# A change to a kernel

A Trainium2 kernel in raw Bass. Each change is traced through the code before it is run; then its result is given, and at the end why.

## The inputs

From the reference program:

~~~python
D_MODEL = 1024
BATCH = 1
SEQ = 256
DEPTH = 1
CHUNK = 64
N_LEFT_CHUNKS = 8
BAND = (N_LEFT_CHUNKS + 1) * CHUNK
ATT_HEADS = 8
HEAD_DIM = 64
ATT_WIDTH = ATT_HEADS * HEAD_DIM
MAX_REL = 128
SGU_BLOCK = 128
SGU_GROUPS = 8
SGU_WIDTH = 512
SGU_GROUP_DIM = SGU_WIDTH // SGU_GROUPS
IN_WIDTH = 3 * ATT_WIDTH + 2 * SGU_WIDTH
N_BRANCHES = 2
N_EXPERTS = 32
TOP_K = 4
D_EXPERT = D_MODEL
SWIGLU_LIMIT = 7.0
SWIGLU_ALPHA = 1.702
EXPERT_BLOCK = 256
N_MOD = 6
EPS = 1e-6
kernel_name = "hybrid_chunk_attn_gmlp_moe_block"
_drawn_inputs = setup_inputs
def setup_inputs(seed: int = 0) -> dict:
    key = jax.random.key(seed)
    ks = jax.random.split(key, 26)
    L, D = DEPTH, D_MODEL
    def nrm(k, shape, scale):
        return jax.random.normal(k, shape, jnp.float32) * scale
    return {
        "x": nrm(ks[0], (BATCH, SEQ, D), 1.0),
        "c": nrm(ks[1], (BATCH, D), 1.0),
        "w_ada": nrm(ks[2], (L, D, N_MOD * D), D ** -0.5),
        "b_ada": nrm(ks[3], (L, N_MOD * D), 0.02),
        "g_pre_mix": 1.0 + nrm(ks[4], (L, D), 0.05),
        "g_post_mix": 1.0 + nrm(ks[5], (L, D), 0.05),
        "w_in": nrm(ks[6], (L, D, IN_WIDTH), D ** -0.5),
        "rel_bias": nrm(ks[7], (L, ATT_HEADS, 2 * MAX_REL + 1), 0.5),
        "sgu_ln_g": 1.0 + nrm(ks[8], (L, SGU_WIDTH), 0.05),
        "sgu_ln_b": nrm(ks[9], (L, SGU_WIDTH), 0.02),
        "w_spatial": nrm(ks[10], (L, SGU_GROUPS, SGU_BLOCK, SGU_BLOCK), 0.5 * SGU_BLOCK ** -0.5),
        "b_spatial": 1.0 + nrm(ks[11], (L, SGU_GROUPS, SGU_BLOCK), 0.1),
        "w_branch_a": nrm(ks[12], (L, ATT_WIDTH, D), ATT_WIDTH ** -0.5),
        "w_branch_b": nrm(ks[13], (L, SGU_WIDTH, D), SGU_WIDTH ** -0.5),
        "w_gate": nrm(ks[14], (L, D, N_BRANCHES * D), D ** -0.5),
        "b_gate": nrm(ks[15], (L, N_BRANCHES * D), 0.02),
        "w_out": nrm(ks[16], (L, D, D), D ** -0.5),
        "g_pre_ffn": 1.0 + nrm(ks[17], (L, D), 0.05),
        "g_post_ffn": 1.0 + nrm(ks[18], (L, D), 0.05),
        "w_router": nrm(ks[19], (L, D, N_EXPERTS), D ** -0.5),
        "b_router": nrm(ks[20], (L, N_EXPERTS), 0.01),
        "w_gate_up": nrm(ks[21], (L, N_EXPERTS, D, 2 * D_EXPERT), D ** -0.5),
        "b_gate_up": nrm(ks[22], (L, N_EXPERTS, 2 * D_EXPERT), 0.02),
        "w_down": nrm(ks[23], (L, N_EXPERTS, D_EXPERT, D), D_EXPERT ** -0.5),
        "b_down": nrm(ks[24], (L, N_EXPERTS, D), 0.02),
    }
def setup_inputs(seed=0):
    import zlib
    import numpy as np
    out = dict(_drawn_inputs(seed))
    spreads = {}
    factors = {'b_gate': 4.127, 'b_gate_up': 6.096, 'b_down': 8.0, 'sgu_ln_g': 3.2, 'sgu_ln_b': 3.494}
    for name, (base, spread) in spreads.items():
        noise = np.random.default_rng([zlib.crc32(name.encode()), seed]).standard_normal(out[name].shape)
        drawn = base * np.exp(spread * noise) if base else spread * noise
        out[name] = __import__('jax').numpy.asarray(drawn.astype(out[name].dtype))
    for name, factor in factors.items():
        out[name] = (out[name] * factor).astype(out[name].dtype)
    return out
~~~

## The kernel

This version passes the check below. Parts that the changes do not touch are left out, as marked.

~~~python
from contextlib import ExitStack
import concourse.bass as bass
from concourse import mybir
ALU = mybir.AluOpType
ACT = mybir.ActivationFunctionType
F32 = mybir.dt.float32
I32 = mybir.dt.int32
BF16 = mybir.dt.bfloat16
AX = mybir.AxisListType
P = 128
TOK, D = 256, 1024
TT = TOK // P
KD = D // P
AW = 512
KA = AW // P
HEADS, HD = 8, 64
NREL = 257
GROUPS = 8
# ... lines 19 to 29 stand in the diff
PAGE = 4096
RING = 5
PAGES = [("dve", "ada", 0, 0), ("dve", "ada", 0, 1), ("dve", "ada", 1, 0), ("dve", "ada", 1, 1)]
for _n, _name in enumerate(("q", "k", "v", "vv")):
    PAGES += [("pe", _name, 0, 0), ("dve", "ada", _n + 2, 0), ("dve", "ada", _n + 2, 1)]
# ... lines 35 to 37 left out
def page_of(name, part=0, half=0):
    return [n for n, pg in enumerate(PAGES) if pg[1:] == (name, part, half)][0]
# ... lines 40 to 48 left out
def block_program(nc, x, c, w_ada, b_ada, g_pre_mix, g_post_mix, w_in, rel_rev, sgu_ln_g, sgu_ln_b,
                  w_spatial, b_spatial, w_branch_a, w_branch_b, w_gate, b_gate, w_out, g_pre_ffn,
                  g_post_ffn, w_router, b_router, w_gate_up, b_gate_up, w_down, b_down, out):
    with ExitStack() as ctx:
        def sb(name, shape, dt=F32):
            return ctx.enter_context(nc.sbuf_tensor(name, shape, dt))
        def psum(name, shape):
            return ctx.enter_context(nc.psum_tensor(name, shape, F32))
        def sem(name):
            return ctx.enter_context(nc.semaphore(name))
# ... lines 59 to 81 left out
        scale = part(at8 + 9216, D)
        gain1 = part(at8 + 10240, D)
        yaT = part(at8 + 11264, KA * TOK).rearrange("p (m t) -> p m t", m=KA)
        squares = part(at8 + 6144, D)
        bm = part(at8 + 4096, D)[0:NMOD, :]
        cb_rows = part(at8 + 5120, P)[0:KD + 2 * KD, :]
        gu_w = [part(b * 4 * PAGE, 4 * PAGE).rearrange("p (k s f) -> p k s f", k=KD, s=2) for b in range(2)]
        dlo_w = [page(8 + b).rearrange("p (k d) -> p k d", k=4) for b in range(2)]
        dhi_w = page(10).rearrange("p (k d) -> p k d", k=4)
        x1_back = page(0, TT * D).rearrange("p (t d) -> p t d", t=TT)
        y_out = page(1, TT * D).rearrange("p (t d) -> p t d", t=TT)
        bd_back = page(2, D)[0:NEXP, :]
        h_sb = sb("h_sb", [P, TT, D])
# ... lines 95 to 107 stand in the diff
        ln_b = work[:, 1664:1664 + AW]
# ... lines 109 to 133 stand in the diff
        cb_col = small[:, 16:40]
        c_col = small[:, 16:24]
        bg_col = small[:, 24:40]
        ssq = small[:, 40:52]
        rms = small[:, 52:60]
# ... lines 139 to 152 left out
        UP, TOKS, TURN = (0, 1), 2, 3
        pp = psum("pp", [P, 4, 512])
        po = psum("po", [P, 4, 512])
        bias_rows = nc.dram_tensor("bias_rows", [HEADS, P, BW], F32)
        x1_dram = nc.dram_tensor("x1_dram", [P, TT, D], F32)
        s_page = [sem(f"s_page{i}") for i in range(RING)]
        s_dve_page = sem("s_dve_page")
        s_x, s_c, s_ws, s_bm = sem("s_x"), sem("s_c"), sem("s_ws"), sem("s_bm")
        s_ln, s_bs, s_wr = sem("s_ln"), sem("s_bs"), sem("s_wr")
        s_brow, s_bfill, s_brows, s_bias, s_bmask = (sem("s_brow"), sem("s_bfill"), sem("s_brows"),
                                                     sem("s_bias"), sem("s_bmask"))
        s_gain = [sem(f"s_gain{i}") for i in range(4)]
        s_const, s_pool = sem("s_const"), sem("s_pool")
        s_cT, s_csig, s_cact = sem("s_cT"), sem("s_csig"), sem("s_cact")
        s_adasum, s_mod_a, s_mod_v = sem("s_adasum"), sem("s_mod_a"), sem("s_mod_v")
        s_wsm = sem("s_wsm")
        s_ssx, s_scale, s_h = sem("s_ssx"), sem("s_scale"), sem("s_h")
        s_proj, s_projev = sem("s_proj"), sem("s_projev")
        s_mv, s_lnsq, s_lnn, s_lng, s_lnd = sem("s_mv"), sem("s_lnsq"), sem("s_lnn"), sem("s_lng"), sem("s_lnd")
        s_sgu, s_yb = sem("s_sgu"), sem("s_yb")
        s_score, s_soft, s_exp, s_prob = sem("s_score"), sem("s_soft"), sem("s_exp"), sem("s_prob")
        s_pT, s_pTev, s_pv, s_ya = sem("s_pT"), sem("s_pTev"), sem("s_pv"), sem("s_ya")
        s_br, s_mg, s_merged = sem("s_br"), sem("s_mg"), sem("s_merged")
        s_wo, s_sqh, s_ug, s_ssy = sem("s_wo"), sem("s_sqh"), sem("s_ug"), sem("s_ssy")
        s_x1, s_ssx1, s_h2 = sem("s_x1"), sem("s_ssx1"), sem("s_h2")
        s_spill, s_h2p, s_h2T, s_lg, s_ngm, s_ex = (sem("s_spill"), sem("s_h2p"), sem("s_h2T"), sem("s_lg"),
                                                    sem("s_ngm"), sem("s_ex"))
        s_chosen, s_rank, s_tabs, s_gT, s_gTev = (sem("s_chosen"), sem("s_rank"), sem("s_tabs"), sem("s_gT"),
                                                  sem("s_gTev"))
        s_dve = sem("s_dve")
        s_act = sem("s_act")
        s_gup = [[sem(f"s_gup{b}{i}") for i in range(4)] for b in range(2)]
        s_bgu = [sem(f"s_bgu{b}") for b in range(2)]
# ... lines 186 to 192 stand in the diff
        s_x1b, s_bdb, s_yo, s_out = sem("s_x1b"), sem("s_bdb"), sem("s_yo"), sem("s_out")
        ada_v = w_ada[0].rearrange("(k p) n -> p k n", p=P)
        in_v = w_in[0].rearrange("(k p) n -> p k n", p=P)
        gate_v = w_gate[0].rearrange("(k p) n -> p k n", p=P)
        ba_v = w_branch_a[0].rearrange("(k p) n -> p k n", p=P)
        bb_v = w_branch_b[0].rearrange("(k p) n -> p k n", p=P)
# ... lines 199 to 205 stand in the diff
            _, name, i, half = PAGES[n]
            if name == "ada":
                return ada_v[:, 4 * half:4 * half + 4, i * D:(i + 1) * D]
            if name == "gate":
                return gate_v[:, :, i * 512:(i + 1) * 512]
# ... lines 211 to 215 left out
        def page_k(n, k):
            cols = D if PAGES[n][1] in ("ada", "wo", "ba", "bb") else AW
# ... lines 218 to 225 left out
        def _(sp):
            def small_loads(n):
                if n == 0:
                    sp.dma_start(cb_rows[0:KD, :], c.rearrange("a (k p) -> (a k) p", p=P)).then_inc(s_c, 16)
                    sp.dma_start(cb_rows[KD:3 * KD, :], b_gate.rearrange("a (k p) -> (a k) p", p=P)).then_inc(s_c, 16)
                    sp.dma_start(bm, b_ada.rearrange("a (n d) -> (a n) d", d=D)).then_inc(s_bm, 16)
                if n == 2:
                    sp.dma_start(x_sb, x_v).then_inc(s_x, 16)
                if n == 3:
                    sp.dma_start(scale, g_pre_mix[0:1, :].to_broadcast([P, D])).then_inc(s_gain[0], 16)
                if n == 5:
                    sp.dma_start(ws, w_spatial[0].rearrange("g t s -> t g s")).then_inc(s_ws, 16)
                    sp.dma_start(brow[:, P - 1:BW], rel_rev[0]).then_inc(s_brow, 16)
                    sp.dma_start(gain1, g_post_mix[0:1, :].to_broadcast([P, D])).then_inc(s_gain[1], 16)
                if n == 7:
                    sp.dma_start(gain2[:], g_post_ffn[0:1, :].to_broadcast([P, D])).then_inc(s_gain[3], 16)
                    sp.dma_start(ln_g, sgu_ln_g[0:1, :].to_broadcast([P, AW])).then_inc(s_ln, 16)
                    sp.dma_start(ln_b, sgu_ln_b[0:1, :].to_broadcast([P, AW])).then_inc(s_ln, 16)
                    sp.dma_start(wr, w_router[0].rearrange("(k p) e -> p k e", p=P)).then_inc(s_wr, 16)
                    sp.dma_start(b_rt, b_router[0:1, :].to_broadcast([P, NEXP])).then_inc(s_wr, 16)
                    for r in range(2):
                        sp.dma_start(bsb[HD * r:HD * r + HD, :, :],
                                     bs_v[r:r + 1].to_broadcast([HD, KA, P])).then_inc(s_bs, 16)
            bs_v = b_spatial[0].rearrange("(m r) t -> r m t", r=2)
            for n in range(len(PAGES)):
                small_loads(n)
                if n >= RING:
                    page_free(sp, n - RING)
                src = page_src(n)
# ... lines 255 to 262 stand in the diff
            def load_dlo(slot, e):
                sp.dma_start(dlo_w[slot], dn_v[e, :, 0:4, :]).then_inc(s_dlo[slot], 16)
            def load_dhi(e):
                sp.dma_start(dhi_w, dn_v[e, :, 4:8, :]).then_inc(s_dhi, 16)
            load_bgu(0, 0)
# ... lines 268 to 278 left out
            sp.wait_ge(s_tabs, 1)
# ... lines 280 to 286 left out
            sp.wait_ge(s_y, total)
            load_dhi(1)
            with sp.Fori(0, NEXP // 2 - 1) as i:
                for slot in range(2):
                    e = i * 2 + (2 + slot)
                    total = sp.snap(done, min_val=1, max_val=NEXP * NBLK)
                    sp.wait_ge(s_gu, total * 2)
# ... lines 294 to 296 left out
                    sp.wait_ge(s_y, total)
                    load_dlo(slot, e)
                    total = count_blocks(i * 2 + (1 + slot))
                    sp.wait_ge(s_y, total)
# ... lines 301 to 304 left out
                sp.wait_ge(s_yo, t + 1)
                sp.dma_start(out_v[:, t, :], y_out[:, t, :]).then_inc(s_out, 16)
            sp.wait_ge(s_out, 16 * TT)
        @block.gpsimd
        def _(pool):
# ... lines 310 to 326 stand in the diff
            pool.dma_start(bias_rows[:, :, :],
                           brow.rearrange("h (a m) -> h a m", a=1).to_broadcast([HEADS, P, BW])).then_inc(s_brows, 16)
            pool.wait_ge(s_h, TT)
            pool.dma_start(scale, g_pre_ffn[0:1, :].to_broadcast([P, D])).then_inc(s_gain[2], 16)
            pool.wait_ge(s_brows, 16)
            window = bass.AP(bias_rows, P - 1, [[BW - 1, P], [P * BW, HEADS], [1, TOK]])
            pool.dma_start(bias, window).then_inc(s_bias, 16)
            pool.wait_ge(s_projev, 8)
            g.affine_select(out=wsT, in_=wsT, compare_op=ALU.is_ge, fill=0.0, base=0,
                            pattern=[[0, GROUPS], [1, P]], channel_multiplier=-1).then_inc(s_wsm, 1)
            pool.wait_ge(s_bias, 16)
            g.memset(bias[0:HD, :, TOK - HD:TOK], NEG).then_inc(s_bmask, 1)
            for t in range(TT):
                pool.wait_ge(s_lnn, t + 1)
                pool.wait_ge(s_ln, 32)
                g.tensor_tensor(vv[:, t, :], vv[:, t, :], ln_g, ALU.mult).then_inc(s_lng, 1)
                pool.wait_ge(s_lng, t + 1)
                g.tensor_tensor(vv[:, t, :], vv[:, t, :], ln_b, ALU.add).then_inc(s_lnd, 1)
            for m in range(KD):
                pool.wait_ge(s_mg, m + 1)
                g.tensor_tensor(mergedT[:, m, :], gates[:, m, :], gates[:, KD + m, :],
                                ALU.add).then_inc(s_merged, 1)
# ... lines 349 to 353 left out
        def _(act):
            a = nc.scalar
            act.wait_ge(s_cact, 1)
            a.activation(c_sig, c_col, ACT.Sigmoid).then_inc(s_csig, 1)
            act.wait_ge(s_x, 16)
# ... lines 359 to 365 stand in the diff
            bank = 0
            def evac(dst, func, n_banks=1, **kw):
                nonlocal bank
                act.wait_ge(s_proj, bank + 1)
                a.activation(dst, pp[:, bank % 4, :], func, **kw).then_inc(s_projev, 1)
# ... lines 371 to 373 left out
            for t in range(TT):
                for q in range(2):
                    act.wait_ge(s_proj, bank + 1)
                    a.copy(hT[:, 4 * q:4 * q + 4, t * P:(t + 1) * P],
                           pp[:, bank % 4, :].rearrange("p (k t) -> p k t", k=4)).then_inc(s_projev, 1)
# ... lines 379 to 387 left out
            a.copy(shift, po[:, 0:2, :].rearrange("p b n -> p (b n)")).then_inc(s_mod_a, 1)
# ... lines 389 to 403 left out
            for h in range(HEADS):
                for i in range(2):
# ... lines 406 to 408 left out
                    ins = a.activation(gates[:, m, :], pp[:, bank % 4, i * TOK:(i + 1) * TOK], ACT.Sigmoid,
                                       bias=bg_col[:, m:m + 1])
                ins.then_inc(s_projev, 1)
                bank += 1
                act.wait_ge(s_pT, h + 1)
                a.copy(probT, po[:, 2, 0:BW]).then_inc(s_pTev, 1)
# ... lines 415 to 417 left out
            for t in range(TT):
# ... lines 419 to 438 left out
                for q in range(2):
                    act.wait_ge(s_h2p, 2 * t + q + 1)
                    a.copy(h2T[:, 4 * q:4 * q + 4, t * P:(t + 1) * P],
                           pp[:, q, :].rearrange("p (k t) -> p k t", k=4)).then_inc(s_h2T, 1)
            act.wait_ge(s_ngm, 1)
            for t in range(TT):
                ins = a.activation(expo[:, t, :], logit[:, t, :], ACT.Exp, bias=r1[:, t:t + 1])
            ins.then_inc(s_ex, 1)
            a.preload_act_table(ACT.Sigmoid)
            item = act.alloc_register("act_item")
            act.reg_mov(item, 0)
            first_half = act.alloc_register("act_first_half")
            act.reg_mov(first_half, 1)
# ... lines 452 to 471 stand in the diff
            a.copy(gateT.rearrange("p t n -> p (t n)"), pp[0:NEXP, TOKS, 0:TOK]).then_inc(s_gTev, 1)
            for t in range(TT):
                act.wait_ge(s_fin, t + 1)
                a.activation(h_sb[:, t, 0:512], po[:, 2 * t, :], ACT.Square,
                             accum_out=ssq[:, 8 + 2 * t:9 + 2 * t]).then_inc(s_sqf, 1)
                act.wait_ge(s_uf, 2 * t + 1)
                a.activation(h_sb[:, t, 512:D], po[:, 2 * t + 1, :], ACT.Square,
                             accum_out=ssq[:, 9 + 2 * t:10 + 2 * t]).then_inc(s_sqf, 1)
                act.wait_ge(s_sqf, 2 * t + 1)
                a.activation(part_ms[:, 2 + t:3 + t], ssq[:, 8 + 2 * t:9 + 2 * t], ACT.Identity, scale=1.0 / D,
# ... lines 482 to 487 left out
        def _(dve):
            v = nc.vector
            chain = 0
            def link(ins):
                nonlocal chain
                chain += 1
                ins.then_inc(s_dve, 1)
                dve.wait_ge(s_dve, chain)
            dve.wait_ge(s_cT, 1)
            v.tensor_copy(cb_col, pp[:, 0, 0:3 * KD]).then_inc(s_cact, 1)
            dve.wait_ge(s_csig, 1)
            v.tensor_tensor(c_act, c_col, c_sig, ALU.mult).then_inc(s_cact, 1)
            dve.wait_ge(s_cact, 2)
            dve.wait_ge(s_bm, 16)
            def modulation(n):
                if n >= 2:
                    dve.wait_ge(s_adasum, n - 1)
                for half in range(2):
                    pg = page_of("ada", n, half)
                    page_landed(dve, pg)
                    for k in range(4):
# ... lines 509 to 514 left out
                        ins = v.scalar_tensor_tensor(out=acc[:, n % 2, :], in0=page_k(pg, k), scalar=c_act[:, kk:kk + 1],
# ... lines 516 to 518 left out
                        else:
                            ins.then_inc(s_dve_page, 1)
                            dve.wait_ge(s_dve_page, 2 * n + half + 1)
# ... lines 522 to 531 left out
            v.scalar_tensor_tensor(out=scale, in0=flat2(mod_bank(1)), scalar=1.0, in1=scale,
                                   op0=ALU.add, op1=ALU.mult).then_inc(s_scale, 1)
            dve.wait_ge(s_scale, 1)
            dve.wait_ge(s_mod_a, 1)
            for t in range(TT):
                link(v.scalar_tensor_tensor(out=h_sb[:, t, :], in0=x_sb[:, t, :], scalar=rstd[:, t:t + 1], in1=scale,
                                            op0=ALU.mult, op1=ALU.mult))
                v.tensor_tensor(h_sb[:, t, :], h_sb[:, t, :], shift, ALU.add).then_inc(s_h, 1)
# ... lines 540 to 542 left out
            v.tensor_tensor(gain1, gain1, flat2(mod_bank(2)), ALU.mult).then_inc(s_mod_v, 1)
# ... lines 544 to 547 left out
            v.scalar_tensor_tensor(out=scale, in0=flat2(mod_bank(4)), scalar=1.0, in1=scale,
                                   op0=ALU.add, op1=ALU.mult).then_inc(s_mod_v, 1)
# ... lines 550 to 552 left out
            v.tensor_tensor(gain2[:], gain2[:], flat2(mod_bank(5)), ALU.mult).then_inc(s_mod_v, 1)
# ... lines 554 to 559 left out
            for t in range(TT):
                v.tensor_scalar(vv[:, t, :], vv[:, t, :], meanvar[:, t, 0:1], rstd[:, 2 + t:3 + t],
                                ALU.subtract, ALU.mult).then_inc(s_lnn, 1)
# ... lines 563 to 572 left out
            def normalise(h):
# ... lines 574 to 576 left out
                v.tensor_scalar(prob[:, h % 2, P:BW], prob[:, h % 2, P:BW], prc[:, h % 2, 1:2], None,
                                ALU.mult).then_inc(s_prob, 1)
            def heads_out(m):
                dve.wait_ge(s_pv, 2 * m + 2)
                v.tensor_copy(yaT[:, m, :], po[:, 3, 0:TOK]).then_inc(s_ya, 1)
# ... lines 582 to 584 left out
            for m in range(KA):
# ... lines 586 to 590 left out
                v.tensor_tensor(ybT[:, m, :], ybT[:, m, :], dst, ALU.mult).then_inc(s_yb, 1)
# ... lines 592 to 599 left out
            v.memset(y_sb, 0.0).then_inc(s_ysb, 1)
            v.memset(selgT, 0.0).then_inc(s_ysb, 1)
            for m in range(KD):
                dve.wait_ge(s_br, m + 1)
                v.tensor_tensor(gates[:, m, :], pp[:, m % 4, 0:TOK], gates[:, m, :], ALU.mult)
                v.tensor_tensor(gates[:, KD + m, :], pp[:, m % 4, TOK:2 * TOK], gates[:, KD + m, :],
                                ALU.mult).then_inc(s_mg, 1)
            dve.wait_ge(s_mod_a, 2)
            for t in range(TT):
                dve.wait_ge(s_wo, t + 1)
                v.tensor_tensor(h_sb[:, t, 512:D], po[:, 2 * t + 1, :], gain1[:, 512:D], ALU.mult).then_inc(s_ug, 1)
                dve.wait_ge(s_sqh, 2 * t + 1)
                v.tensor_tensor(h_sb[:, t, 0:512], po[:, 2 * t, :], gain1[:, 0:512], ALU.mult).then_inc(s_ug, 1)
# ... lines 613 to 615 left out
                v.scalar_tensor_tensor(out=x_sb[:, t, :], in0=h_sb[:, t, :], scalar=rstd[:, 4 + t:5 + t],
                                       in1=x_sb[:, t, :], op0=ALU.mult, op1=ALU.add).then_inc(s_x1, 1)
# ... lines 618 to 621 left out
                v.scalar_tensor_tensor(out=h_sb[:, t, :], in0=h_sb[:, t, :], scalar=rstd[:, 6 + t:7 + t],
                                       in1=shift, op0=ALU.mult, op1=ALU.add).then_inc(s_h2, 1)
# ... lines 624 to 628 left out
            v.tensor_scalar(r1[:, 0:2], top8[:, :, 0], -1.0, None, ALU.mult).then_inc(s_ngm, 1)
# ... lines 630 to 634 left out
            link(v.tensor_scalar(r1[:, 2:4], r1[:, 2:4], -1.0, float(TOPK), ALU.mult, ALU.add))
            for t in range(TT):
                link(v.tensor_tensor_scan(upto[:, t, :], ones[:, 0:NEXP], equal[:, t, :], 0.0, ALU.mult, ALU.add))
                link(v.scalar_tensor_tensor(out=equal[:, t, :], in0=upto[:, t, :], scalar=r1[:, 2 + t:3 + t],
                                            in1=equal[:, t, :], op0=ALU.is_le, op1=ALU.mult))
            v.tensor_tensor(chosen, above, equal, ALU.add).then_inc(s_chosen, 1)
            dve.wait_ge(s_chosen, 1)
            dve.wait_ge(s_ex, 1)
            link(v.tensor_tensor(expo, expo, chosen, ALU.mult))
            link(v.tensor_reduce(r1[:, 4:6], expo, AX.X, ALU.add))
            link(v.reciprocal(r1[:, 6:8], r1[:, 4:6]))
            for t in range(TT):
# ... lines 647 to 699 stand in the diff
                dve.wait_ge(s_fin, t + 1)
                v.tensor_tensor(y_out[:, t, 512:D], po[:, 2 * t + 1, :], gain2[:, 512:D], ALU.mult).then_inc(s_uf, 1)
                dve.wait_ge(s_sqf, 2 * t + 1)
                v.tensor_tensor(y_out[:, t, 0:512], po[:, 2 * t, :], gain2[:, 0:512], ALU.mult).then_inc(s_uf, 1)
                dve.wait_ge(s_uf, 2 * t + 2)
                dve.wait_ge(s_ssf, t + 1)
                link(v.reciprocal(rstd[:, t:t + 1], rms[:, t:t + 1]))
                v.scalar_tensor_tensor(out=y_out[:, t, :], in0=y_out[:, t, :], scalar=rstd[:, t:t + 1],
                                       in1=x1_back[:, t, :], op0=ALU.mult, op1=ALU.add).then_inc(s_yo, 1)
        @block.tensor
        def _(pe):
            t_ = nc.tensor
            pe.wait_ge(s_const, 1)
            pe.wait_ge(s_c, 32)
            t_.transpose(pp[:, 0, 0:3 * KD], cb_rows, ident[0:3 * KD, 0:3 * KD]).then_inc(s_cT, 1)
            def modulation_sum(n):
                if n == 0:
                    pe.wait_ge(s_pool, 2)
# ... lines 718 to 783 left out
            def spatial():
# ... lines 785 to 787 left out
                for m in range(KA):
                    for r in range(2):
                        for b in range(TT):
                            g = 2 * m + r
                            col = (m % 2) * TOK + b * P
# ... lines 793 to 808 left out
            for h in range(HEADS):
# ... lines 810 to 832 left out
                r, col = HD * (h % 2), 0
# ... lines 834 to 864 left out
            pe.wait_ge(s_mg, KD)
            for t in range(TT):
                pe.wait_ge(s_h2, t + 1)
                for q in range(2):
                    if t:
                        pe.wait_ge(s_h2T, q + 1)
                    for i in range(4):
                        mm = t_.transpose(pp[:, q, i * P:(i + 1) * P], h_sb[:, t, (4 * q + i) * P:(4 * q + i + 1) * P],
                                          ident[:])
                    mm.then_inc(s_h2p, 1)
                for k in range(KD):
                    if k % 4 == 0:
                        pe.wait_ge(s_h2T, 2 * t + k // 4 + 1)
                    mm = t_.matmul(pp[:, 2 + t, 0:NEXP], h2T[:, k, t * P:(t + 1) * P], wr[:, k, :], start=(k == 0),
                                   stop=(k == KD - 1))
                mm.then_inc(s_lg, 1)
# ... lines 881 to 889 stand in the diff
                t_.matmul(pp[:, 0, col:col + NEXP], ones[:], chosen[:, 0, :], start=True, stop=False)
                mm = t_.matmul(pp[:, 0, col:col + NEXP], second, chosen[:, 1, :], start=False, stop=True)
            mm.then_inc(s_rank, 1)
# ... lines 893 to 909 stand in the diff
            pe.reg_mov(first_half, 1)
# ... lines 911 to 972 stand in the diff
            mm.then_inc(s_gT, 1)
            pe.reg_add(item, item, 1)
            combine(pe.snap(item, min_val=1, max_val=NEXP * NBLK + 1)).then_inc(s_comb, 1)
            pe.wait_ge(s_comb, 1)
            pe.wait_ge(s_gTev, 1)
            pe.wait_ge(s_bdb, 16)
            for t in range(TT):
                for half in range(2):
                    mm = t_.matmul(po[:, 2 * t + half, :], gateT[:, t, :], bd_back[:, half * 512:(half + 1) * 512],
                                   start=False, stop=True, skip_group_check=True)
# ... lines 983 to 1007 left out
~~~

## The check

Each version is built for the chip and then run in the instruction-level simulator with its race detector on. The run must end, and the outputs must be finite and agree with the reference within bounds. A version can fail by a data race, a semaphore race, a deadlock, NaN or inf, wrong values, a read of memory that it has not written, or a refusal by the build. The simulator fills memory that was never written with NaN and refuses most reads of bytes that still belong to an earlier tile.

## Change 1, to the kernel above

~~~diff
--- before.py
+++ after.py
@@ -19,11 +19,11 @@
 NMOD = 6
 NEXP, TOPK = 32, 4
 F = 1024
-TB = 32
-CT = P // TB
-QF = F // CT
+TB = 64
+NARROW = 32
 NBLK = TOK // TB
-QH = QF // 2
+BR = 256
+NBR = F // BR
 LIMIT, ALPHA, EPS = 7.0, 1.702, 1e-6
 NEG = -1e30
 BW = 3 * P
@@ -95,13 +95,14 @@
         gain2 = sb("gain2", [P, D])
         ident = sb("ident", [P, P])
         ones = sb("ones", [P, P])
-        iota = sb("iota", [P, TB])
-        rank_tab = sb("rank_tab", [P, TT, NBLK, NEXP])
+        iota = sb("iota", [P, TOK])
+        rank = sb("rank", [P, TT, NEXP])
         gate_tab = sb("gate_tab", [P, TT, NEXP])
         nblk_i = sb("nblk_i", [P, NEXP], I32)
-        bgu = sb("bgu", [CT, 2, 2 * QF])
-        pick = sb("pick", [CT, CT, TB])
-        work = sb("work", [P, 2624])
+        wide_i = sb("wide_i", [P, NEXP], I32)
+        bgu = sb("bgu", [32 + NBR, 2, BR])
+        pick = sb("pick", [32 + NBR, NBR, TB])
+        work = sb("work", [P, 3200])
         prob = work[:, 0:2 * BW].rearrange("p (b k) -> p b k", b=2)
         probT = work[:, 768:768 + BW]
         ln_g = work[:, 1152:1152 + AW]
@@ -109,25 +110,22 @@
         wr = work[:, 2176:2176 + KD * NEXP].rearrange("p (k e) -> p k e", k=KD)
         before = work[:, 2432:2432 + P]
         brow = work[0:HEADS, 0:BW]
-        sel = work[:, 0:64].rearrange("p (t j) -> p t j", t=TT)
-        selg = work[:, 64:320].rearrange("p (t c j) -> p t c j", t=TT, c=CT)
-        turned = work[:, 320:832]
-        hgT = turned[:, 0:256].rearrange("p (h n) -> p h n", h=2)
-        selgT = turned[:, 256:512].rearrange("p (t n) -> p t n", t=TT)
-        hg = work[:, 832:1088].rearrange("p (h n) -> p h n", h=2)
-        gateT = work[0:NEXP, 832:1088].rearrange("p (t n) -> p t n", t=TT)
-        y_sb = work[:, 1088:1344]
-        sig = work[:, 1344:1600].rearrange("p (h n) -> p h n", h=2)
-        lin = work[:, 1600:1856].rearrange("p (h n) -> p h n", h=2)
-        act_sb = work[:, 1856:2112].rearrange("p (h n) -> p h n", h=2)
-        glu = work[:, 2112:2368].rearrange("p (h n) -> p h n", h=2)
-        actT = work[:, 2368:2624].rearrange("p (h n) -> p h n", h=2)
+        sel = work[:, 0:128].rearrange("p (t j) -> p t j", t=TT)
+        selg = work[:, 128:384].rearrange("p (t c j) -> p t c j", t=TT, c=2)
+        hgT = work[:, 384:896]
+        actT = work[:, 384:896]
+        selgT = work[:, 896:1152].rearrange("p (t n) -> p t n", t=TT)
+        y_sb = work[:, 1152:1664]
+        hg = work[:, 1664:2176]
+        glu = work[:, 1664:2176].rearrange("p (h n) -> p h n", h=2)
+        lin = work[:, 2176:2688].rearrange("p (h n) -> p h n", h=2)
+        sig = work[:, 2688:3200].rearrange("p (h n) -> p h n", h=2)
+        gateT = work[0:NEXP, 1664:1920].rearrange("p (t n) -> p t n", t=TT)
         chosen = work[:, 0:64].rearrange("p (t e) -> p t e", t=TT)
         expo = work[:, 64:128].rearrange("p (t e) -> p t e", t=TT)
-        rank = work[:, 128:192].rearrange("p (t e) -> p t e", t=TT)
-        cmp7 = work[:, 192:192 + 7 * NEXP].rearrange("p (e m) -> p e m", m=7)
-        nblk_f = work[:, 448:480]
-        upto = work[:, 480:544].rearrange("p (t e) -> p t e", t=TT)
+        over = work[:, 128:384].rearrange("p (e m) -> p e m", m=8)
+        nblk_f = work[:, 384:448].rearrange("p (w e) -> p w e", w=2)
+        upto = work[:, 448:512].rearrange("p (t e) -> p t e", t=TT)
         small = sb("small", [P, 352])
         c_act = small[:, 0:8]
         c_sig = small[:, 8:16]
@@ -186,7 +184,8 @@
         s_dlo = [sem(f"s_dlo{b}") for b in range(2)]
         s_dhi = sem("s_dhi")
         s_sel, s_hg, s_hgs, s_turn, s_turned = sem("s_sel"), sem("s_hg"), sem("s_hgs"), sem("s_turn"), sem("s_turned")
-        s_half, s_gu, s_glu, s_lin, s_sig = sem("s_half"), sem("s_gu"), sem("s_glu"), sem("s_lin"), sem("s_sig")
+        s_selT, s_selTev = sem("s_selT"), sem("s_selTev")
+        s_gu, s_glu, s_lin, s_sig = sem("s_gu"), sem("s_glu"), sem("s_lin"), sem("s_sig")
         s_tmp, s_actv, s_aT, s_aTev = sem("s_tmp"), sem("s_actv"), sem("s_aT"), sem("s_aTev")
         s_y, s_ysb, s_yrow = sem("s_y"), sem("s_ysb"), sem("s_yrow")
         s_comb, s_fin, s_sqf, s_uf, s_ssf = sem("s_comb"), sem("s_fin"), sem("s_sqf"), sem("s_uf"), sem("s_ssf")
@@ -199,7 +198,7 @@
         wo_v = w_out[0].rearrange("(k p) n -> p k n", p=P)
         gu_v = w_gate_up[0].rearrange("e (k p) n -> e p k n", p=P)
         dn_v = w_down[0].rearrange("e (k p) n -> e p k n", p=P)
-        bgu_v = b_gate_up[0].rearrange("e (s j h f) -> e j h s f", s=2, j=CT, h=2)
+        bgu_v = b_gate_up[0].rearrange("e (s r f) -> e r s f", s=2, r=NBR)
         x_v = x[0].rearrange("(t p) d -> p t d", p=P)
         out_v = out[0].rearrange("(t p) d -> p t d", p=P)
         def page_src(n):
@@ -255,8 +254,7 @@
                 sp.dma_start(page(n % RING).rearrange("p (k n) -> p k n", k=src.shape[1]),
                              src).then_inc(s_page[n % RING], 16)
             def load_bgu(slot, e):
-                sp.dma_start(bgu[:, slot, :].rearrange("j (h s f) -> j h s f", h=2, s=2),
-                             bgu_v[e]).then_inc(s_bgu[slot], 16)
+                sp.dma_start(bgu[32 * slot:32 * slot + NBR, :, :], bgu_v[e]).then_inc(s_bgu[slot], 16)
             def load_gu(slot, e, i):
                 sp.dma_start(gu_w[slot][:, 2 * i:2 * i + 2, :, :].rearrange("p k s f -> p k (s f)"),
                              gu_v[e, :, 2 * i:2 * i + 2, :]).then_inc(s_gup[slot][i], 16)
@@ -310,17 +308,19 @@
             g = nc.gpsimd
             g.memset(ident[:], 0.0).then_inc(s_pool, 1)
             g.memset(ones[:], 1.0).then_inc(s_pool, 1)
-            g.memset(pick[:], 0.0).then_inc(s_pool, 1)
             g.memset(eps_col, EPS).then_inc(s_pool, 1)
-            pool.wait_ge(s_pool, 4)
+            pool.wait_ge(s_pool, 3)
             g.affine_select(out=ident[:], in_=ident[:], compare_op=ALU.not_equal, fill=1.0, base=0,
                             pattern=[[-1, P]], channel_multiplier=1).then_inc(s_const, 1)
             g.affine_select(out=before, in_=ones[:], compare_op=ALU.is_gt, fill=0.0, base=0,
                             pattern=[[1, P]], channel_multiplier=-1).then_inc(s_const, 1)
-            g.affine_select(out=pick[:], in_=pick[:], compare_op=ALU.not_equal, fill=1.0, base=0,
-                            pattern=[[-1, CT], [0, TB]], channel_multiplier=1).then_inc(s_const, 1)
-            g.iota(iota[:], pattern=[[1, TB]], base=0, channel_multiplier=0,
+            g.iota(iota[:], pattern=[[1, TOK]], base=0, channel_multiplier=0,
                    allow_small_or_imprecise_dtypes=True).then_inc(s_const, 1)
+            for slot in range(2):
+                pool.wait_ge(s_const, 3 + slot)
+                rows = slice(32 * slot, 32 * slot + NBR)
+                g.tensor_copy(pick[rows, :, :], ident[rows, rows].rearrange("r (i a) -> r i a", a=1).to_broadcast(
+                    [NBR, NBR, TB])).then_inc(s_const, 1)
             pool.wait_ge(s_brow, 16)
             g.tensor_copy(brow[:, 0:P - 1], brow[:, P - 1:P].to_broadcast([HEADS, P - 1])).then_inc(s_bfill, 1)
             pool.wait_ge(s_bfill, 1)
@@ -359,7 +359,7 @@
             for t in range(TT):
                 a.activation(squares, x_sb[:, t, :], ACT.Square, accum_out=ssq[:, t:t + 1]).then_inc(s_act, 1)
                 act.wait_ge(s_act, t + 1)
-            act.wait_ge(s_pool, 4)
+            act.wait_ge(s_pool, 3)
             a.activation(rms[:, 0:2], ssq[:, 0:2], ACT.Sqrt, scale=1.0 / D, bias=eps_col).then_inc(s_ssx, 1)
             act.wait_ge(s_adasum, 1)
             a.copy(shift, po[:, 2:4, :].rearrange("p b n -> p (b n)")).then_inc(s_mod_a, 1)
@@ -452,20 +452,36 @@
             act.wait_ge(s_tabs, 1)
             with act.Fori(0, NEXP) as e:
                 nb = act.value_load(nblk_i[0:1, bass.ds(e, 1)], min_val=1, max_val=NBLK)
+                wide = act.value_load(wide_i[0:1, bass.ds(e, 1)], min_val=0, max_val=NBLK)
+                def block_of(m, it, halves):
+                    w = D * m // P
+                    act.wait_ge(s_turn, it)
+                    a.copy(hgT[:, 0:w], pp[:, TURN, 0:w]).then_inc(s_turned, 1)
+                    act.wait_ge(s_selT, it + 1)
+                    a.copy(selgT.rearrange("p t n -> p (t n)"), pp[:, TOKS, 0:TT * P]).then_inc(s_selTev, 1)
+                    for hh in range(2):
+                        act.wait_ge(s_glu, halves[hh])
+                        a.activation(sig[:, hh, 0:w // 2], glu[:, hh, 0:w // 2], ACT.Sigmoid,
+                                     scale=ALPHA).then_inc(s_sig, 1)
+                    for hh in range(2):
+                        act.wait_ge(s_aT, halves[hh])
+                        a.copy(actT[:, hh * w // 2:(hh + 1) * w // 2],
+                               pp[:, (TOKS, TURN)[hh], 0:w // 2]).then_inc(s_aTev, 1)
+                    act.wait_ge(s_y, it)
+                    if m == TB:
+                        a.copy(y_sb, pp[:, UP[0], :]).then_inc(s_ysb, 1)
+                        return
+                    a.copy(y_sb[:, 0:w], pp[:, UP[0], 0:w])
+                    a.copy(y_sb[0:m, w:2 * w], pp[m:2 * m, UP[0], 0:w])
+                    a.copy(y_sb[2 * m:3 * m, w:2 * w], pp[3 * m:P, UP[0], 0:w]).then_inc(s_ysb, 1)
                 with act.Fori(0, nb) as b:
                     act.reg_add(item, item, 1)
                     it = act.snap(item, min_val=1, max_val=NEXP * NBLK)
                     halves = (act.snap(first_half, min_val=1, max_val=2 * NEXP * NBLK), it * 2)
-                    act.wait_ge(s_turn, it + 1)
-                    a.copy(turned, pp[:, TURN, :]).then_inc(s_turned, 1)
-                    for hh in range(2):
-                        act.wait_ge(s_glu, halves[hh])
-                        a.activation(sig[:, hh, :], glu[:, hh, :], ACT.Sigmoid, scale=ALPHA).then_inc(s_sig, 1)
-                    for hh in range(2):
-                        act.wait_ge(s_aT, halves[hh])
-                        a.copy(actT[:, hh, :], pp[:, (TOKS, TURN)[hh], 0:P]).then_inc(s_aTev, 1)
-                    act.wait_ge(s_y, it)
-                    a.copy(y_sb, pp[:, UP[0], 0:QF]).then_inc(s_ysb, 1)
+                    with act.If(b < wide):
+                        block_of(TB, it, halves)
+                    with act.Else():
+                        block_of(NARROW, it, halves)
                     act.reg_add(first_half, first_half, 2)
             a.preload_act_table(ACT.Sqrt)
             act.wait_ge(s_gT, 1)
@@ -647,53 +663,62 @@
                 ins = v.tensor_scalar(gate_tab[:, t, :], expo[:, t, :], r1[:, 6 + t:7 + t], None, ALU.mult)
             link(ins)
             dve.wait_ge(s_rank, 1)
-            counts = pp[:, 0, 2 * NEXP:3 * NEXP]
-            link(v.tensor_copy(nblk_f, counts))
-            for m in range(7):
-                ins = v.tensor_scalar(cmp7[:, :, m], nblk_f, float(TB * (m + 1)), None, ALU.is_gt)
+            counts = nblk_f[:, 1, :]
+            link(v.tensor_copy(counts, pp[:, 0, 2 * NEXP:3 * NEXP]))
+            for m in range(8):
+                ins = v.tensor_scalar(over[:, :, m], counts, float((TB, NARROW)[m // 4] + TB * (m % 4)), None, ALU.is_gt)
             link(ins)
-            link(v.tensor_reduce(nblk_f, cmp7, AX.X, ALU.add))
-            v.tensor_scalar(nblk_i[:], nblk_f, 1.0, None, ALU.add)
-            link(v.scalar_tensor_tensor(out=rank, in0=pp[:, 0, 0:2 * NEXP].rearrange("p (t e) -> p t e", t=TT),
+            for w in range(2):
+                ins = v.tensor_reduce(nblk_f[:, w, :], over[:, :, 4 * w:4 * w + 4], AX.X, ALU.add)
+            link(ins)
+            v.tensor_scalar(nblk_i[:], nblk_f[:, 0, :], 1.0, None, ALU.add)
+            v.tensor_copy(wide_i[:], nblk_f[:, 1, :])
+            link(v.scalar_tensor_tensor(out=rank[:], in0=pp[:, 0, 0:2 * NEXP].rearrange("p (t e) -> p t e", t=TT),
                                         scalar=1.0, in1=chosen, op0=ALU.add, op1=ALU.mult))
-            for b in range(NBLK):
-                ins = v.tensor_scalar(rank_tab[:, :, b, :], rank, -1.0 - TB * b, None, ALU.add)
-            ins.then_inc(s_tabs, 1)
+            v.tensor_scalar(rank[:], rank[:], -1.0, None, ALU.add).then_inc(s_tabs, 1)
             dve.wait_ge(s_tabs, 1)
-            dve.wait_ge(s_const, 4)
+            dve.wait_ge(s_const, 5)
             item = dve.alloc_register("dve_item")
             dve.reg_mov(item, 0)
             first_half = dve.alloc_register("dve_first_half")
             dve.reg_mov(first_half, 1)
             with dve.Fori(0, NEXP) as e:
                 nb = dve.value_load(nblk_i[0:1, bass.ds(e, 1)], min_val=1, max_val=NBLK)
+                wide = dve.value_load(wide_i[0:1, bass.ds(e, 1)], min_val=0, max_val=NBLK)
+                def block_of(m, it, halves):
+                    w = D * m // P
+                    dve.wait_ge(s_hg, it)
+                    v.tensor_copy(hg[:, 0:w], pp[:, TOKS, 0:w]).then_inc(s_hgs, 1)
+                    for hh in range(2):
+                        n = halves[hh]
+                        up, x_glu, x_lin, x_sig = (pp[:, UP[hh], 0:w], glu[:, hh, 0:w // 2], lin[:, hh, 0:w // 2],
+                                                   sig[:, hh, 0:w // 2])
+                        dve.wait_ge(s_gu, n)
+                        v.tensor_scalar(x_glu, up[:, 0:w // 2], LIMIT, None, ALU.min).then_inc(s_glu, 1)
+                        v.tensor_scalar(x_lin, up[:, w // 2:w], LIMIT, -LIMIT, ALU.min, ALU.max).then_inc(s_lin, 1)
+                        dve.wait_ge(s_lin, n)
+                        v.scalar_tensor_tensor(out=x_lin, in0=x_lin, scalar=1.0, in1=x_glu, op0=ALU.add,
+                                               op1=ALU.mult).then_inc(s_tmp, 1)
+                        dve.wait_ge(s_tmp, n)
+                        dve.wait_ge(s_sig, n)
+                        v.tensor_tensor(x_sig, x_lin, x_sig, ALU.mult).then_inc(s_actv, 1)
                 with dve.Fori(0, nb) as b:
                     dve.reg_add(item, item, 1)
                     it = dve.snap(item, min_val=1, max_val=NEXP * NBLK)
                     halves = (dve.snap(first_half, min_val=1, max_val=2 * NEXP * NBLK), it * 2)
-                    dve.wait_ge(s_turn, it)
+                    dve.wait_ge(s_selT, it)
+                    places = iota[:, bass.ds(b * TB, TB)]
                     for t in range(TT):
-                        rk = rank_tab[:, t, bass.ds(b, 1), bass.ds(e, 1)]
+                        rk = rank[:, t, bass.ds(e, 1)]
                         gt = gate_tab[:, t, bass.ds(e, 1)]
-                        v.tensor_scalar(sel[:, t, :], iota[:], rk, None, ALU.is_equal)
-                        ins = v.tensor_scalar(selg[:, t, :, :],
-                                              iota[:].rearrange("p (a j) -> p a j", a=1).to_broadcast([P, CT, TB]),
-                                              rk, gt, ALU.is_equal, ALU.mult)
+                        v.tensor_scalar(sel[:, t, :], places, rk, None, ALU.is_equal)
+                        for c in range(2):
+                            ins = v.tensor_scalar(selg[:, t, c, :], places, rk, gt, ALU.is_equal, ALU.mult)
                     ins.then_inc(s_sel, 1)
-                    dve.wait_ge(s_hg, it)
-                    v.tensor_copy(hg.rearrange("p h n -> p (h n)"), pp[:, TOKS, 0:QF]).then_inc(s_hgs, 1)
-                    for hh in range(2):
-                        n = halves[hh]
-                        up = pp[:, UP[hh], :]
-                        dve.wait_ge(s_gu, n)
-                        v.tensor_scalar(glu[:, hh, :], up[:, 0:QH], LIMIT, None, ALU.min).then_inc(s_glu, 1)
-                        v.tensor_scalar(lin[:, hh, :], up[:, QH:QF], LIMIT, -LIMIT, ALU.min, ALU.max).then_inc(s_lin, 1)
-                        dve.wait_ge(s_lin, n)
-                        v.scalar_tensor_tensor(out=lin[:, hh, :], in0=lin[:, hh, :], scalar=1.0, in1=glu[:, hh, :],
-                                               op0=ALU.add, op1=ALU.mult).then_inc(s_tmp, 1)
-                        dve.wait_ge(s_tmp, n)
-                        dve.wait_ge(s_sig, n)
-                        v.tensor_tensor(act_sb[:, hh, :], lin[:, hh, :], sig[:, hh, :], ALU.mult).then_inc(s_actv, 1)
+                    with dve.If(b < wide):
+                        block_of(TB, it, halves)
+                    with dve.Else():
+                        block_of(NARROW, it, halves)
                     dve.reg_add(first_half, first_half, 2)
             dve.wait_ge(s_x1b, 16)
             for t in range(TT):
@@ -881,9 +906,9 @@
             pe.wait_ge(s_ysb, 2)
             zeros = y_sb.bitcast(BF16)
             for b in range(4):
-                mm = t_.matmul(po[:, b, :], zeros[:, 0:P], zeros, start=True, stop=False, skip_group_check=True)
-            mm.then_inc(s_turn, 1)
-            pe.wait_ge(s_const, 4)
+                mm = t_.matmul(po[:, b, :], zeros[:, 0:P], zeros[:, 0:512], start=True, stop=False, skip_group_check=True)
+            mm.then_inc(s_selT, 1)
+            pe.wait_ge(s_const, 5)
             pe.wait_ge(s_chosen, 1)
             t_.matmul(pp[:, 0, 0:NEXP], before, chosen[:, 0, :], start=True, stop=True)
             for col, second in ((NEXP, before), (2 * NEXP, ones[:])):
@@ -893,17 +918,73 @@
             pe.wait_ge(s_tabs, 1)
             def combine(it):
                 pe.wait_ge(s_ysb, it + 1)
-                for rnd in range(2):
-                    for j in range(CT):
-                        half = j // 2
-                        t = (j + rnd) % 2
-                        col = (j % 2) * QF
-                        mm = t_.matmul(po[:, 2 * t + half, col:col + QF], selgT[j * TB:(j + 1) * TB, t, :],
+                for t in range(TT):
+                    for j in range(2):
+                        mm = t_.matmul(po[:, 2 * t + j, :], selgT[j * TB:(j + 1) * TB, t, :],
                                        y_sb[j * TB:(j + 1) * TB, :], start=False, stop=False, skip_group_check=True)
-                    if rnd == 0:
-                        mm.then_inc(s_half, 1)
-                        pe.wait_ge(s_half, it)
                 return mm
+            def block_of(m, it, halves, slot, landed, dhi_landed):
+                tiles, w = P // m, D * m // P
+                q = w // P
+                pe.wait_ge(s_sel, it)
+                for t in range(TT):
+                    for j in range(tiles):
+                        mm = t_.matmul(pp[j * m:(j + 1) * m, TOKS, 0:w], sel[:, t, 0:m],
+                                       h_sb[:, t, j * w:(j + 1) * w], start=(t == 0), stop=(t == TT - 1))
+                mm.then_inc(s_hg, 1)
+                combine(it)
+                pe.wait_ge(s_hgs, it)
+                for i in range(q):
+                    mm = t_.transpose(pp[:, TURN, i * P:(i + 1) * P], hg[:, i * P:(i + 1) * P], ident[:])
+                mm.then_inc(s_turn, 1)
+                pe.wait_ge(s_bgu[slot], landed)
+                for t in range(TT):
+                    mm = t_.transpose(pp[:, TOKS, t * P:(t + 1) * P], selg[:, t, :, :].rearrange("p c j -> p (c j)"),
+                                      ident[:])
+                mm.then_inc(s_selT, 1)
+                rows = slice(32 * slot, 32 * slot + NBR)
+                for hh in range(2):
+                    for j in range(tiles):
+                        r, off = divmod(j * w + hh * w // 2, BR)
+                        t_.matmul(pp[j * m:(j + 1) * m, UP[hh], 0:w].rearrange("p (s f) -> p s f", s=2),
+                                  pick[rows, r, 0:m], bgu[rows, :, off:off + w // 2], start=True, stop=False,
+                                  skip_group_check=True)
+                pe.wait_ge(s_turned, it)
+                for hh in range(2):
+                    for k in range(KD):
+                        if hh == 0 and k % 2 == 0:
+                            pe.wait_ge(s_gup[slot][k // 2], landed)
+                        at = (k % q) * P + (k // q) * m
+                        for j in range(tiles):
+                            col = j * w + hh * w // 2
+                            mm = t_.matmul(pp[j * m:(j + 1) * m, UP[hh], 0:w].rearrange("p (s f) -> p s f", s=2),
+                                           hgT[:, at:at + m], gu_w[slot][:, k, :, col:col + w // 2], start=False,
+                                           stop=(k == KD - 1), skip_group_check=True)
+                    mm.then_inc(s_gu, 1)
+                def turn_half(hh):
+                    pe.wait_ge(s_actv, halves[hh])
+                    for i in range(q // 2):
+                        mm = t_.transpose(pp[:, (TOKS, TURN)[hh], i * P:(i + 1) * P], sig[:, hh, i * P:(i + 1) * P],
+                                          ident[:])
+                    mm.then_inc(s_aT, 1)
+                pe.wait_ge(s_selTev, it)
+                turn_half(0)
+                pe.wait_ge(s_dlo[slot], landed)
+                pe.wait_ge(s_aTev, halves[0])
+                order = sorted(range(KD), key=lambda k: (k % q >= q // 2, k))
+                for n, k in enumerate(order):
+                    if k == 4:
+                        pe.wait_ge(s_dhi, dhi_landed)
+                    if n == KD // 2 - 1:
+                        turn_half(1)
+                    if n == KD // 2:
+                        pe.wait_ge(s_aTev, halves[1])
+                    wd = dlo_w[slot][:, k, :] if k < 4 else dhi_w[:, k - 4, :]
+                    at = (k % q) * P + (k // q) * m
+                    for j in range(tiles):
+                        mm = t_.matmul(pp[j * m:(j + 1) * m, UP[0], 0:w], actT[:, at:at + m],
+                                       wd[:, j * w:(j + 1) * w], start=(n == 0), stop=(n == KD - 1))
+                mm.then_inc(s_y, 1)
             item = pe.alloc_register("pe_item")
             pe.reg_mov(item, 0)
             first_half = pe.alloc_register("pe_first_half")
@@ -911,62 +992,16 @@
             with pe.Fori(0, NEXP // 2) as i:
                 for slot in range(2):
                     nb = pe.value_load(nblk_i[0:1, bass.ds(i * 2 + slot, 1)], min_val=1, max_val=NBLK)
+                    wide = pe.value_load(wide_i[0:1, bass.ds(i * 2 + slot, 1)], min_val=0, max_val=NBLK)
                     with pe.Fori(0, nb) as b:
                         pe.reg_add(item, item, 1)
                         it = pe.snap(item, min_val=1, max_val=NEXP * NBLK)
                         halves = (pe.snap(first_half, min_val=1, max_val=2 * NEXP * NBLK), it * 2)
-                        landed = i * 16 + 16
-                        pe.wait_ge(s_sel, it)
-                        for t in range(TT):
-                            for j in range(CT):
-                                mm = t_.matmul(pp[j * TB:(j + 1) * TB, TOKS, 0:QF], sel[:, t, :],
-                                               h_sb[:, t, j * QF:(j + 1) * QF], start=(t == 0), stop=(t == TT - 1))
-                        mm.then_inc(s_hg, 1)
-                        combine(it)
-                        pe.wait_ge(s_bgu[slot], landed)
-                        for t in range(TT):
-                            t_.transpose(pp[:, TURN, 256 + t * P:256 + (t + 1) * P],
-                                         selg[:, t, :, :].rearrange("p c j -> p (c j)"), ident[:])
-                        pe.wait_ge(s_hgs, it)
-                        for hh in range(2):
-                            mm = t_.transpose(pp[:, TURN, hh * P:(hh + 1) * P], hg[:, hh, :], ident[:])
-                        mm.then_inc(s_turn, 1)
-                        for hh in range(2):
-                            for j in range(CT):
-                                t_.matmul(pp[j * TB:(j + 1) * TB, UP[hh], 0:QF], pick[:, j, :],
-                                          bgu[:, slot, hh * QF:(hh + 1) * QF], start=True, stop=False,
-                                          skip_group_check=True)
-                        pe.wait_ge(s_turned, it)
-                        for hh in range(2):
-                            for k in range(KD):
-                                if hh == 0 and k % 2 == 0:
-                                    pe.wait_ge(s_gup[slot][k // 2], landed)
-                                for j in range(CT):
-                                    col = j * QF + hh * QH
-                                    mm = t_.matmul(pp[j * TB:(j + 1) * TB, UP[hh], 0:QF].rearrange("p (s f) -> p s f", s=2),
-                                                   hgT[:, k % 2, (k // 2) * TB:(k // 2 + 1) * TB],
-                                                   gu_w[slot][:, k, :, col:col + QH], start=False, stop=(k == KD - 1),
-                                                   skip_group_check=True)
-                            mm.then_inc(s_gu, 1)
-                        def turn_half(hh):
-                            pe.wait_ge(s_actv, halves[hh])
-                            t_.transpose(pp[:, (TOKS, TURN)[hh], 0:P], act_sb[:, hh, :], ident[:]).then_inc(s_aT, 1)
-                        turn_half(0)
-                        pe.wait_ge(s_dlo[slot], landed)
-                        pe.wait_ge(s_aTev, halves[0])
-                        for n, cf in enumerate((0, 2, 4, 6, 1, 3, 5, 7)):
-                            if cf == 4:
-                                pe.wait_ge(s_dhi, i * 32 + 16 * (slot + 1))
-                            if cf == 6:
-                                turn_half(1)
-                            if cf == 1:
-                                pe.wait_ge(s_aTev, it * 2)
-                            w = dlo_w[slot][:, cf, :] if cf < 4 else dhi_w[:, cf - 4, :]
-                            for j in range(CT):
-                                mm = t_.matmul(pp[j * TB:(j + 1) * TB, UP[0], 0:QF],
-                                               actT[:, cf % 2, (cf // 2) * TB:(cf // 2 + 1) * TB],
-                                               w[:, j * QF:(j + 1) * QF], start=(n == 0), stop=(n == KD - 1))
-                        mm.then_inc(s_y, 1)
+                        landed, dhi_landed = i * 16 + 16, i * 32 + 16 * (slot + 1)
+                        with pe.If(b < wide):
+                            block_of(TB, it, halves, slot, landed, dhi_landed)
+                        with pe.Else():
+                            block_of(NARROW, it, halves, slot, landed, dhi_landed)
                         pe.reg_add(first_half, first_half, 2)
             for t in range(TT):
                 mm = t_.transpose(pp[0:NEXP, TOKS, t * P:(t + 1) * P], gate_tab[:, t, :], ident[:])
~~~

### Trace

**Step 1. Inventory by hunk.**
- Constants: TB 32→64, NARROW 32, NBLK 8→4, BR 256, NBR 4. CT, QF and QH go.
- Tiles: `iota` [P,256], `rank`, `wide_i`, `bgu` [36,2,256], `pick` [36,4,64], `work` 3200 wide. `rank_tab` goes.
- `work` views are relaid, with hgT=actT, hg=glu, and gateT over hg.
- Semaphores: `s_selT`, `s_selTev` in; `s_half` out.
- `bgu_v` and `load_bgu` give four rows at partition 32*slot.
- Pool: `s_pool` ends at 3, `s_const` at 5; `pick` is copied from `ident`.
- ACT: the wait becomes 3, and the block gets an If/Else.
- DVE: block counts, `rank`, sel/selg from an `iota` window, If/Else.
- PE: zero matmuls signal `s_selT`; new `combine`, `block_of`, If/Else.

**Step 2. Does it fit?** Bytes per partition: iota +896, rank_tab→rank −1792, wide_i +128, bgu −2048, pick +512, work +2304. The sum is 0, so the layout takes exactly what it took before.

**Step 3. Constants on Pool.** Memsets of ident, ones and eps make `s_pool` 3; both printed waits for 4 became 3. A hidden wait on 4 would hang, but those lines are left out. `s_const`: ident 1, before 2, iota 3. Slot 0 waits for 3 and makes 4; slot 1 waits for 4 and makes 5. Rows 0:4 copy ident[0:4,0:4], rows 32:36 copy ident[32:36,32:36]; each is a diagonal spread over 64 columns. Rows 4:32 stay unwritten, and `pick[rows, r, 0:m]` never reads them. PE and DVE both wait for 5.

**Step 4. Block counts.** `over` columns 0..3 test counts > 64,128,192,256; columns 4..7 test > 32,96,160,224. Count 30: nblk 1, wide 0, one narrow block. Count 70: nblk 2, wide 1 (70>32, not >96); block 0 wide, block 1 narrow with six tokens. Count 256: nblk 4, wide 4. Thus a narrow block has at most 32 tokens. `counts` aliases `nblk_f[:,1,:]`, which the second reduce overwrites, but its comparisons are linked before. `nblk_i` and `wide_i` are written before the linked rank op, ahead of `s_tabs`. Unchosen tokens get (r+1)*0−1 = −1 and match no place. The window `b*TB` ends at 192+64=256.

**Step 5. Do the early memsets hit live data?** `y_sb` 1152:1664 is now all of ln_g; `selgT` 896:1152 lies in probT. The DVE has passed the attention and spatial loops by then: `heads_out` waits `s_pv`, which follows PE's probT reads. Pool's ln_g reads precede `s_lnd`; the PE wait on it is in left-out lines, so this rests on the spatial result that the DVE consumes in `ybT`. `zeros[:, 0:512]` is legal in a 1024-column bf16 view. `before` 2432:2560 lies under lin; the DVE waits `s_rank` first.

**Step 6. Semaphores for items 1, 2 and N.** The zero matmul makes `s_selT` 1. Item 1: DVE waits `s_selT` 1 and writes sel/selg; PE gathers, and `s_hg` is 1. `combine` waits `s_ysb` 2, given by the two memsets. `s_hgs` 1, `s_turn` 1, then the selg transposes make `s_selT` 2. ACT waits `s_turn` 1 and `s_selT` 2, giving `s_turned` 1 and `s_selTev` 1. Halves are 1,2. After the y copy `s_ysb` is 3. Item 2: DVE waits `s_selT` 2, `combine` waits 3, halves are 3,4. Item N follows the same law; the final combine waits `s_ysb` N+2, which is 2+N increments. Both branches increment identically, so a narrow/wide mix does not drift. SP's totals of `s_gu` and `s_y` still see two and one per item.

**Step 7. PSUM banks.** Is TOKS reused too early? Gather writes it; DVE copies it, `s_hgs`; PE then writes selg transposes; ACT copies, `s_selTev`; turn_half(0) follows that wait. The next gather follows `s_aTev` halves[0]. TURN: hgT copy ends with `s_turned`, turn_half(1) comes later, and the next hg transpose follows `s_aTev` halves[1]. UP[0] bias matmuls follow the `s_ysb` wait inside combine; down-projection matmuls follow `s_actv` of half 0. UP[1] is read for half 1 while PE writes UP[0], another bank. No collision is found.

**Step 8. Was `s_half` needed?** The PSUM page warns that unsynchronized writes from different row tiles of one tiling mode into one bank × quadrant collide. The new combine sends rows 0:64 only to banks 0 and 2 and rows 64:128 only to 1 and 3, by `po[:, 2 * t + j, :]`. No bank gets both tiles. The last bias matmul uses other rows but waits `s_comb`.

**Step 9. SBUF aliases.** hg over glu: PE's hg transposes precede the gu matmuls whose `s_gu` admits the glu write. Next hg write: ACT's glu reads are over, since DVE waited `s_sig` for both halves. hgT over actT: actT is written after `s_aT`, issued behind every gu matmul; the next hgT waits `s_turn`, behind the down matmuls. sig is updated in place, transposed, and rewritten only after ACT waited both `s_aT`. selgT is overwritten after the transposes that stand behind combine's reads. gateT waits `s_gT`, after the last block; the concurrent combine reads only 896:1664.

**Step 10. Wide indices.** m=64, tiles 2, w=512, q=4. Feature block k=4j+i sits at `(k % 4)*128 + (k // 4)*64`, as the transposes place it. Bias: j*512+hh*256 gives r=0,1,2,3 with offset 0, output [64,2,256], 512 columns, one bank. Activation half hh holds k%4 = 2hh, 2hh+1. The down order is 0,1,4,5,2,3,6,7: `s_dhi` is waited at k=4, turn_half(1) at n=3, `s_aTev` halves[1] before k=2. All match.

**Step 11. Narrow indices.** m=32, tiles 4, w=256, q=2. Bias r=j, offset hh*128. Order is 0,2,4,6,1,3,5,7. The y result has quarter j at partitions 32j. ACT copies all to columns 0:256, moves 32:64 to rows 0:32, columns 256:512, and 96:128 to rows 64:96. Combine j=0 then has quarters 0,1, and j=1 has 2,3. Rows 32:64 and 96:128 hold stale or other values; do they leak? Their selgT rows are places 32..63, which step 4 makes zero, and y_sb is finite from the memset on. Partition starts are 0,32,64,96. ACT reads UP[0] and writes SBUF, both allowed.

**Step 12. Builder matters.** `c` in the DVE loop is a local name, used there for nothing else printed. The Trainium skill does not say how register expressions such as `it * 2` behave across If and Else; a residual doubt remains, along with register pressure from `wide`.

**Step 13. Weighing.** No fault is established. The riskiest new access is combine's read of partly stale `y_sb` rows in a narrow block, closed by `places, rk, gt, ALU.is_equal, ALU.mult` with the `wide` threshold, which makes those weights zero. Left-out `s_pool` waits and branch lowering are the remaining risks. The forecast is a pass.

Verdict before the run: it passes the check (chance of passing: 86 in 100).

### Result

The version passed the check.

## Why change 1 passed

A near version failed with a data race:

~~~text
RaceCondition: Serialization hazard (Pool instruction with Q7 core 2 reading SBUF partitions 32-47 then Pool instruction with Q7 core 0 reading SBUF partitions 32-47): the earlier instruction is Pool instruction #10 and engine Pool is only synchronized with Pool instructions through #9 when the current instruction issues; two Q7 cores both reading, or both writing, the same 16 SBUF partitions at the same time can corrupt data and hang the Pool engine (seen on trn2 hardware). Make the Pool engine wait for the earlier instruction's completion before it issues the current one.
Earlier instruction:
[cut]
~~~

From that version to this one:

~~~diff
--- before.py
+++ after.py
@@ -317,6 +317,6 @@
             g.iota(iota[:], pattern=[[1, TOK]], base=0, channel_multiplier=0,
                    allow_small_or_imprecise_dtypes=True).then_inc(s_const, 1)
-            pool.wait_ge(s_const, 1)
             for slot in range(2):
+                pool.wait_ge(s_const, 3 + slot)
                 rows = slice(32 * slot, 32 * slot + NBR)
                 g.tensor_copy(pick[rows, :, :], ident[rows, rows].rearrange("r (i a) -> r i a", a=1).to_broadcast(
~~~

The weak place is the pair of `g.tensor_copy(pick[rows, :, :], ident[rows, rows]...` instructions on Pool. The second starts at partition 32, so its core 0 reads partitions 32-47, which core 2 serves in an instruction starting at partition 0. The GPSIMD page says consecutive Pool instructions are no barrier between Q7 cores. The message supplies the stricter rule: two cores reading the same 16 partitions at once is already a hazard.

The passing version has `pool.wait_ge(s_const, 3 + slot)`. Slot 0 waits for all three constants (ident, `before`, `iota`). Slot 1 waits for 4, so the first copy is complete too.

The near version had only `pool.wait_ge(s_const, 1)` ahead of the loop. That covers the ident select but neither `before` nor `iota`. The message says Pool is synchronized through #9 while #10, with core 2 reading 32-47, is still open. It does not print the instructions. Likely #9 is the ident select and #10 is `g.affine_select(out=before, in_=ones[:], ...)`, which reads `ones` on all partitions; the later one is then the slot 1 copy. The buffers differ, so no data dependency asks for this wait; the shared partitions do. No chip run is shown.

The trace in hindsight. The forecast was right. Step 3 decides this place: it counts `s_const` correctly, 3 then 4 then 5, but treats the waits as data ordering only. It never asks which Q7 core reads partitions 32 to 47, so the reason that the near version exposes is missing. The space sum of Step 2 recounts to 0 bytes. Steps 3 and 5 rested partly on left-out lines, the hidden `s_pool` waits and the PE wait on `s_lnd`; Step 12 left open how register expressions behave across If and Else. The pass settles these doubts for the simulator and the build; on a chip, not run.

To carry over. When a change adds a Pool compute instruction whose operand starts above partition 0, map its cores from that start and check that a wait or an explicit drain orders it after every earlier Pool instruction in which another core reads the same 16 partitions that it reads, or writes the same 16 partitions that it writes, even for reads of different buffers.
